# A change to a kernel

A Trainium2 kernel in raw Bass. Each change is traced through the code before it is run; then its result is given, and at the end why.

## The inputs

From the reference program:

~~~python
D_MODEL = 1024
BATCH = 1
SEQ = 1024
DEPTH = 1
A_HEADS = 4
A_QK_DIM = 64
A_WIDTH = A_HEADS * 2 * A_QK_DIM
Q_BLOCK = 128
N_BUCKETS = 32
MAX_DISTANCE = 128
B_HEADS = 4
B_HEAD_DIM = 64
B_WIDTH = B_HEADS * B_HEAD_DIM
B_DECAY_LORA = 64
B_AAA_LORA = 64
B_GATE_LORA = 128
B_LNX_EPS = 64e-5
C_GROUPS = 4
C_GROUP_DIM = 64
C_WIDTH = C_GROUPS * C_GROUP_DIM
CHUNK = 128
A_COLS = 3 * A_WIDTH
B_COLS = 3 * B_WIDTH + B_DECAY_LORA + B_AAA_LORA + B_GATE_LORA
C_COLS = 2 * C_WIDTH
IN_COLS = A_COLS + B_COLS + C_COLS
MIX_WIDTH = A_WIDTH + B_WIDTH + C_WIDTH
N_EXPERTS = 64
TOP_K = 8
N_GROUPS = 8
TOPK_GROUPS = 4
EXPERTS_PER_GROUP = N_EXPERTS // N_GROUPS
D_EXPERT = 256
D_SHARED = 256
ROUTED_SCALE = 2.5
EXPERT_BLOCK = 256
RMS_EPS = 1e-6
kernel_name = 'hybrid_diffattn_rwkv7_gmlp_moe_block'
~~~

The reference program's inputs, by name, type and shape:

~~~text
x: float32 [1, 1024, 1024]
c: float32 [1, 1024]
w_ada: float32 [1, 1024, 6144]
b_ada: float32 [1, 6144]
norm_pre_mix: float32 [1, 1024]
norm_post_mix: float32 [1, 1024]
norm_pre_ffn: float32 [1, 1024]
norm_post_ffn: float32 [1, 1024]
w_in: float32 [1, 1024, 3072]
w_out: float32 [1, 1024, 1024]
rel_bias_table: float32 [32, 4]
diff_lambda: float32 [1, 4, 64]
diff_subln: float32 [1, 128]
rwkv_mu: float32 [1, 1024]
rwkv_w0: float32 [1, 256]
rwkv_w2: float32 [1, 64, 256]
rwkv_a0: float32 [1, 256]
rwkv_a2: float32 [1, 64, 256]
rwkv_g2: float32 [1, 128, 256]
rwkv_k_k: float32 [1, 256]
rwkv_k_a: float32 [1, 256]
rwkv_r_k: float32 [1, 4, 64]
rwkv_lnx_g: float32 [1, 256]
rwkv_lnx_b: float32 [1, 256]
gmlp_ln_g: float32 [1, 256]
gmlp_ln_b: float32 [1, 256]
gmlp_w_s: float32 [1, 4, 128, 128]
gmlp_b_s: float32 [1, 4, 128]
router_w: float32 [1, 1024, 64]
router_bias: float32 [1, 64]
exp_w1: float32 [1, 64, 1024, 256]
exp_w3: float32 [1, 64, 1024, 256]
exp_w2: float32 [1, 64, 256, 1024]
shared_w1: float32 [1, 1024, 256]
shared_w3: float32 [1, 1024, 256]
shared_w2: float32 [1, 256, 1024]
~~~

## The kernel

This version passes the check below. Parts that the changes do not touch are left out, as marked.

~~~python
import concourse.bass as bass
from concourse import mybir
from contextlib import ExitStack
import math
import numpy as np
F32 = mybir.dt.float32
F32R = mybir.dt.float32r
ALU = mybir.AluOpType
ACT = mybir.ActivationFunctionType
AX = mybir.AxisListType
P = 128
D = 1024
S = 1024
NT = S // P
KC = D // P
BANK = 512
# ... lines 17 to 33 left out
        self.eng, self.sem, self.n = eng, sem, 0
# ... lines 35 to 42 left out
def project(nc, io, dr, keep):
# ... lines 44 to 50 left out
    with ExitStack() as ctx:
        sb = lambda n, s, dt=F32: ctx.enter_context(nc.sbuf_tensor(n, s, dt))
        spent = keep["spent"]
        def sem(n):
            spent.append(ctx.enter_context(nc.semaphore(n)))
            return spent[-1]
        hT = [sb(f"hT_{n}", [P, KC, S], F32R) for n in ("high", "low")]
# ... lines 58 to 81 left out
        ident, upper, eps = keep["ident"], keep["upper"], keep["eps"]
# ... lines 83 to 112 left out
        pieces = [slice(2 * i, 2 * i + 2) for i in range(4)]
        block = ctx.enter_context(nc.Block())
        @block.sync
        def _(sp):
            rows = lambda name: io[name][0].rearrange("(n p) -> n p", p=P)
            for at, name, n in ((0, "b_ada", 48), (48, "norm_pre_mix", 8), (56, "norm_post_mix", 8), (64, "norm_pre_ffn", 8),
                                (72, "norm_post_ffn", 8), (80, "c", 8)):
                sp.dma_start(stack[at:at + n, :], rows(name)).then_inc(stack_in, 16)
# ... lines 121 to 125 left out
            def load_group(g):
                for i, k in enumerate(pieces):
                    sp.dma_start(w_raw[g % 2][:, k, :], w_view[:, k, COLS[g]:COLS[g] + BANK]).then_inc(w_in[g % 2][i], 16)
# ... lines 129 to 136 left out
            def store_pb(u):
                sp.wait_ge(proj_read, u + 1)
                g, t = u // UNITS, u % UNITS
                sp.dma_start(dr["pb"][t * P + 1:(t + 1) * P + 1, (g - PB0) * BANK:(g - PB0 + 1) * BANK], pb[u % 2][:]).then_inc(pb_out[u % 2], 16)
# ... lines 141 to 170 left out
            sp.dma_start(mix_mu[:], io["rwkv_mu"][0:1, :].partition_broadcast(P)).then_inc(mu_in, 16)
# ... lines 172 to 176 left out
            sp.dma_start(dr["rows"][0, HALF:].rearrange("(n p) -> n p", p=P), modT[:]).then_inc(rows_out, 16)
# ... lines 178 to 200 left out
        def _(act):
# ... lines 202 to 205 left out
            def split(g, i):
                act.wait_ge(w_in[g % 2][i], g // 2 * 16 + 16)
                act.copy(w_high[g % 2][:, pieces[i], :], w_raw[g % 2][:, pieces[i], :]).then_inc(high_done, 1)
            for b in range(2):
# ... lines 210 to 215 left out
                for k in range(KC):
# ... lines 217 to 220 left out
                    act.activation(hT[0][:, k, b * BANK:(b + 1) * BANK], at[:], ACT.Identity, scale=col, bias=add).then_inc(hT_high, 1)
# ... lines 222 to 227 left out
            def evacuate(u):
# ... lines 229 to 231 left out
                if g == Z:
                    act.copy(z[:, n, :], src[:]).then_inc(proj_read, 1)
                elif g in (PB0, PB1):
                    if u >= PB0 * UNITS + 2:
                        act.wait_ge(pb_out[u % 2], 16 * ((u - PB0 * UNITS) // 2))
                    act.copy(pb[u % 2][:], src[:]).then_inc(proj_read, 1)
                elif g == V:
                    act.copy(keep["v"][:, n, :], src[:]).then_inc(proj_read, 1)
                else:
# ... lines 241 to 247 left out
                    else:
                        act.copy(dst, src[:]).then_inc(proj_read, 1)
# ... lines 250 to 266 left out
        def _(dve):
# ... lines 268 to 299 left out
            def low(g, i):
                dve.wait_ge(high_done, g * 4 + i + 1)
                tt(w_low[g % 2][:, pieces[i], :], w_raw[g % 2][:, pieces[i], :], w_high[g % 2][:, pieces[i], :], ALU.subtract).then_inc(low_done, 1)
            for b in range(2):
                if b:
                    normalize_x(b)
                for k in range(KC):
# ... lines 307 to 314 left out
                    tt(hT[1][:, k, s], whole, hT[0][:, k, s], ALU.subtract).then_inc(hT_low, 1)
# ... lines 316 to 373 left out
            def bias_of(h):
                dve.wait_ge(bias_mm, h + 1)
                step.then(dve.tensor_copy(st[:, 0:1], ps_s[:, 0:1]))
                ts(bias_rows[:, h, :], ps_s[:, 0:3 * P], st[:, 0:1], None, ALU.subtract).then_inc(bias_rows_ready, 1)
# ... lines 378 to 403 left out
        def _(pe):
            mm = pe.matmul
            pe.wait_ge(stack_in, 16 * 6)
            pe.transpose(ps_m[:, 0:88], stack[:], ident[0:88, 0:88]).then_inc(stack_T, 1)
# ... lines 408 to 425 left out
            PASSES = ((0, 0), (0, 1), (1, 0))
            for u in range(6 * UNITS):
# ... lines 428 to 469 left out
                if u == 5 * UNITS + 3:
                    pe.wait_ge(mod_ready, 2)
                    pe.transpose(ps_m[0:4 * KC, P:2 * P], mod[:], ident[:]).then_inc(mod_T, 1)
# ... lines 473 to 483 left out
def attend(nc, io, dr, keep):
    with ExitStack() as ctx:
        sb = lambda n, s: ctx.enter_context(nc.sbuf_tensor(n, s, F32))
        cleared, keep["spent"] = keep["spent"], []
        spent = keep["spent"]
        def sem(n):
            spent.append(ctx.enter_context(nc.semaphore(n)))
            return spent[-1]
        ident, qT, kT, v, bias = keep["ident"], keep["qT"], keep["kT"], keep["v"], keep["bias"]
# ... lines 493 to 496 left out
        aT = [sb(f"attnT{b}", [P, (NT, NT // 2)[b], P]) for b in range(2)]
# ... lines 498 to 521 left out
        def _(sp):
            sp.dma_start(lp[:], io["diff_lambda"].rearrange("l a b -> l (a b)").partition_broadcast(P)).then_inc(consts_in, 16)
            sp.dma_start(gain[:], io["diff_subln"][0:1, :].partition_broadcast(P)).then_inc(consts_in, 16)
# ... lines 525 to 534 left out
        def _(act):
# ... lines 536 to 546 left out
            def copy_half(i, x):
# ... lines 548 to 551 left out
                act.copy(aT[i % 2][:, a:z, :], ps_t[:, 0:(z - a) * P].rearrange("p (a n) -> p a n", n=P)).then_inc(t_read, 1)
# ... lines 553 to 659 left out
SUB = P // 2
# ... lines 661 to 674 left out
def rwkv_constants(nc, io, dr, keep, sp):
    pr = lambda n: io[n][0:1, :].partition_broadcast(P)
    k = keep["rwkv"]
    for dst, src in ((k["wa0"][:, 0:BW], pr("rwkv_w0")), (k["wa0"][:, BW:], pr("rwkv_a0")),
                     (k["k_k"][:], pr("rwkv_k_k")), (k["k_a"][:], pr("rwkv_k_a")),
                     (k["r_k"][:], io["rwkv_r_k"].rearrange("l a b -> l (a b)").partition_broadcast(P)),
# ... lines 681 to 685 left out
def rwkv(nc, io, dr, keep):
    HALF = math.exp(-0.5)
    with ExitStack() as ctx:
        sb = lambda n, s: ctx.enter_context(nc.sbuf_tensor(n, s, F32))
        cleared, keep["spent"] = keep["spent"], []
        spent = keep["spent"]
        def sem(n):
            spent.append(ctx.enter_context(nc.semaphore(n)))
            return spent[-1]
        bank = [ctx.enter_context(nc.psum_tensor(f"bank{n}", [P, BANK], F32)) for n in range(8)]
        ident = keep["ident"]
# ... lines 697 to 727 left out
        half = lambda h: slice(64 * (h % 2), 64 * (h % 2) + 64)
# ... lines 729 to 739 left out
        at_mm = lambda c, k, e: (c * 7 + k) * 2 + e + 1
# ... lines 741 to 797 left out
        def _(act):
# ... lines 799 to 804 left out
            def copy_pow(c, k, e):
                dst = (pow2, pow4, pow8, None, pow2, pow4)[k]
                act.wait_ge(inv_mm, at_mm(c, k, e))
                if k in (2, 5):
                    q = act.copy(dst[:, e, 0], copies(e)[:, 0:2 * SUB].rearrange("p (h n) -> p h n", h=2))
                else:
                    q = act.copy(dst[:, e], copies(e)[:, 0:4 * SUB].rearrange("p (a h n) -> p a h n", a=2, h=2))
                if k == 4:
                    q = act.copy(rhs_half(chunk[c % 2], e), rhs_sums(e))
                q.then_inc(inv_copy, 1)
            def copy_taT(c):
                act.wait_ge(ta_mm, c + 1)
                act.copy(chunk[c % 2].taT[:], pair(bank[7][:, 2 * P:4 * P])).then_inc(taT_ready, 1)
# ... lines 818 to 830 left out
            def copy_ops(c):
                w = chunk[c % 2]
                act.wait_ge(ops_mm, c + 1)
                act.copy(arT_of[c % 3][:], bank[4][:].rearrange("p (a b n) -> p a b n", a=2, b=2))
                act.copy(w.bkT[:], bank[5][:].rearrange("p (a b n) -> p a b n", a=2, b=2)).then_inc(opsT_ready, 1)
            def copy_y(c):
# ... lines 837 to 839 left out
                act.copy(chunk[c % 2].ys[:], bank[7][:, 0:BW]).then_inc(y_copy, 1)
# ... lines 841 to 848 left out
            def new_state(c, u):
# ... lines 850 to 854 left out
                for e in range(2):
                    q = act.copy(new[half(e), :, e, :], Sx[(i + 1) % 2][half(e)])
# ... lines 857 to 862 left out
            def lr_sigmoid(c):
                act.wait_ge(lr_args, c + 1)
                act.copy(chunk[c % 2].lr[:, 0:64], mixed[c][:, 3 * BW + 64:3 * BW + 128])
                sigmoid(chunk[c % 2].lr[:, 64:256], lr_sig)
            def copy_lrT(c):
                act.wait_ge(lr_mm, c + 1)
                act.copy(chunk[c % 2].lrT[:], bank[6][:, 0:2 * P]).then_inc(lrT_ready, 1)
            def copy_gate(c):
# ... lines 871 to 873 left out
                act.copy(gate[c % 6][:], bank[7][:, 0:BW]).then_inc(g_ready, 1)
            def copy_X(c):
# ... lines 876 to 878 left out
                act.copy(chunk[c % 2].rhs[:, 1, :], bank[7][:, BW:2 * BW]).then_inc(X_ready, 1)
# ... lines 880 to 937 left out
        def _(dve):
# ... lines 939 to 948 left out
            def add(c, k, e):
                w = chunk[c % 2]
                dst, src = (w.inv[:, heads(e), :], sums(e)) if k < 4 else (rhs_half(w, e), rhs_sums(e))
                dve.wait_ge(inv_mm, at_mm(c, k, e))
# ... lines 953 to 959 left out
            def lr_values(c):
                w = chunk[c % 2]
                dve.wait_ge(lr_sig, c + 1)
                stt(w.lr[:, 64:128], w.lr[:, 64:128], 2.0, one[:].to_broadcast([P, 64]), ALU.mult, ALU.subtract).then_inc(lr_ready, 1)
# ... lines 964 to 1114 left out
        def _(pe):
# ... lines 1116 to 1178 left out
            def transpose_ta(c):
# ... lines 1180 to 1185 left out
                for a in range(2):
                    q = pe.transpose(bank[7][:, (2 + a) * P:(3 + a) * P], w.rhs[:, 0, a * P:(a + 1) * P], ident[:])
# ... lines 1188 to 1198 left out
            def state(c, u):
                w, ops = chunk[c % 2], operands_of[c % 3]
                pe.wait_ge(U_ready, 2 * c + u + 1)
                for a in range(2):
                    o = [bank[6][half(e), 2 * P + a * BD:2 * P + (a + 1) * BD] for e in range(2)]
# ... lines 1204 to 1224 left out
            def transpose_ops(c):
                w, ops = chunk[c % 2], operands_of[c % 3]
                pe.wait_ge(operands, c + 1)
                for a in range(2):
                    for x in range(2):
                        o = slice((2 * a + x) * P, (2 * a + x + 1) * P)
                        src = w.rhs[:, 0, a * P:(a + 1) * P] if x == 0 else ops[:, 0, a * P:(a + 1) * P]
                        pe.transpose(bank[4][:, o], src, ident[:])
                        q = pe.transpose(bank[5][:, o], ops[:, 1 + x, a * P:(a + 1) * P], ident[:])
                q.then_inc(ops_mm, 1)
            def grams(c):
                w = chunk[c % 2]
                pe.wait_ge(opsT_ready, c + 1)
                for a in range(2):
                    for x in range(2):
                        at = (2 * a + x) * P
                        for u in range(2):
                            for e in range(2):
                                q = mm(bank[4 + e][sub(u), at:at + P], w.bkT[half(e), a, x, sub(u)], arT_of[c % 3][half(e), a, :, sub(u)], start=True, stop=True)
                q.then_inc(gram_mm, 1)
            def A(c):
                w = chunk[c % 2]
                pe.wait_ge(masked, c + 1)
                for a in range(2):
                    for u in range(2):
                        for e in range(2):
                            q = mm(bank[4 + e][sub(u), a * SUB:(a + 1) * SUB], arT_of[c % 3][half(e), a, 0, sub(u)], w.bkT[half(e), a, 0, sub(u)], start=True, stop=True)
# ... lines 1252 to 1263 left out
            def transpose_lr(c):
# ... lines 1265 to 1270 left out
                for n in range(2):
                    q = pe.transpose(bank[6][:, n * P:(n + 1) * P], w.lr[:, n * P:(n + 1) * P], ident[:])
# ... lines 1273 to 1329 left out
E, F, TOP_K, NG, TOPK_GROUPS = 64, 256, 8, 8, 4
EG = E // NG
FC = F // P
ROUTED_SCALE = 2.5
BLOCKS = E + (S * TOP_K - E) // P
NB = BLOCKS + 6
# ... lines 1336 to 1342 stand in the diff
    def __init__(self, sb, bank, j):
        f = lambda n, *s: sb(f"{n}{j}", [P, *s])
        self.t0, self.t1, self.p0, self.p1 = bank[4 * j:4 * j + 4]
        self.ym, self.x, self.x2, self.h2, self.ysh = (f(n, D) for n in ("ymix_tile", "x_in", "x2_tile", "h2_tile", "y_shared"))
        self.yT, self.h2T = f("ymixT", KC, P), f("h2T", KC, P)
        self.sq = f("squares", D)
# ... lines 1349 to 1354 left out
        self.dest = sb(f"list_dest{j}", [P, TOP_K], mybir.dt.int32)
        self.sg, self.acts, self.aT = f("sh_sig", F), f("sh_act", F), f("sh_actT", FC, P)
def norm_route(nc, io, dr, keep):
    with ExitStack() as ctx:
        sb = lambda n, s, dt=F32: ctx.enter_context(nc.sbuf_tensor(n, s, dt))
        sem = lambda n: ctx.enter_context(nc.semaphore(n))
# ... lines 1361 to 1366 stand in the diff
        e_bias = sb("router_bias", [P, E])
        ones, strict, before = sb("ones", [P, P]), sb("strict", [P, P]), sb("group_before", [P, NG, NG])
        ids, list_at = sb("ids", [P, NT]), sb("list_at", [P, E])
        lane = [RouteLane(sb, bank, 0)]
        assert nc.sbuf_base + 3 * D * 4 == YMIX_AT
        lane.append(RouteLane(sb, bank, 1))
# ... lines 1373 to 1377 left out
        ps_a, ps_b, ps_c = lane[0].t0, lane[0].t1, lane[1].t0
# ... lines 1379 to 1392 left out
        row_of = lambda n: dr["rows"][:, n * D:(n + 1) * D].partition_broadcast(P)
        kp = lambda x: x.rearrange("(k p) n -> p k n", p=P)
        rows = lambda t: slice(t * P, (t + 1) * P)
# ... lines 1396 to 1398 left out
        def _(sp):
            load_y = lambda t: sp.dma_start(lane[t % 2].ym[:], dr["ymix"][rows(t), :]).then_inc(ym_in[t % 2], 16)
            load_x = lambda t: sp.dma_start(lane[t % 2].x[:], io["x"][0][rows(t), :]).then_inc(x_in[t % 2], 16)
            for t in range(2):
                load_x(t)
            for dst, src in ((post[:], row_of(2)), (scale[:], row_of(4)), (shift[:], row_of(3)),
                             (e_bias[:], io["router_bias"][0:1, :].partition_broadcast(P)),
                             (ones[:], io["c_ones"]), (strict[:], io["c_strict"]), (before[:], io["c_before"]),
                             (ids[:], io["c_ids"]), (list_at[:], io["c_list_at"].partition_broadcast(P)),
                             (thr[:], io["c_thresholds"]), (iota_b[:], io["c_iota_b"].partition_broadcast(P)),
# ... lines 1409 to 1424 left out
            for r in range(-1, NT + 2):
# ... lines 1426 to 1428 left out
                if r + 1 < NT:
                    t = r + 1
                    sp.wait_ge(x2_done, t + 1)
                    sp.dma_start(dr["x2"][rows(t), :], lane[t % 2].x2[:]).then_inc(x2_out[t % 2], 16)
# ... lines 1433 to 1435 left out
                    sp.dma_start(dr["h2"][rows(t), 0:D], lane[t % 2].h2[:]).then_inc(h2_out[t % 2], 16)
                if r >= 2:
                    t = r - 2
                    sp.wait_ge(ysh_done, 2 * t + 2)
                    sp.dma_start(dr["acc"][rows(t), :], lane[t % 2].ysh[:]).then_inc(acc_out[t % 2], 16)
# ... lines 1441 to 1444 left out
        def _(pool):
# ... lines 1446 to 1450 left out
            for t in range(NT):
                w = lane[t % 2]
                pool.wait_ge(pos_done, t + 1)
                pool.dma_start(dr["h2"][rows(t), D:], w.wt[:]).then_inc(W_out[t % 2], 16)
                for n in range(TOP_K):
                    pool.indirect_dma_start(flat, bass.IndirectOffsetOnAxis(ap=w.dest[:, n:n + 1], axis=0), ids[:, t:t + 1], None).then_inc(lists_out[t % 2], 16)
# ... lines 1457 to 1459 left out
            pool.indirect_dma_start(list_rows[:], None, dr["lists"], bass.IndirectOffsetOnAxis(ap=row[:], axis=0)).then_inc(rows_in, 16)
# ... lines 1461 to 1464 left out
            for n in range(3):
                pool.wait_ge(idx_ready, n + 1)
                pool.indirect_dma_start(keep["xg"][n][:], None, dr["h2"], bass.IndirectOffsetOnAxis(ap=idx[n][:], axis=0),
                                         bounds_check=S - 1, oob_is_err=False).then_inc(keep["xg_in"][n], 16)
        @block.scalar
        def _(act):
# ... lines 1471 to 1473 left out
            def y_copy(t):
# ... lines 1475 to 1478 left out
                act.copy(w.yT[:, 0:4, :], k4(w.t0[:]))
                act.copy(w.yT[:, 4:8, :], k4(w.t1[:])).then_inc(yT_done, 1)
            def y_norm(t):
                w = lane[t % 2]
                act.wait_ge(proj_mm, t + 1)
                act.activation(w.sq[:, 0:BANK], w.p0[:], ACT.Square, accum_out=w.st[:, 0:1])
                act.activation(w.sq[:, BANK:], w.p1[:], ACT.Square, accum_out=w.st[:, 1:2]).then_inc(sq_done, 1)
# ... lines 1486 to 1494 left out
            def h_copy(t):
# ... lines 1496 to 1499 left out
                act.copy(w.h2T[:, 0:4, :], k4(w.t0[:]))
                act.copy(w.h2T[:, 4:8, :], k4(w.t1[:])).then_inc(h2T_done, 1)
            def shared_sig(t):
                w = lane[t % 2]
                act.wait_ge(arg_done, t + 1)
                step.then(act.activation(w.sg[:], w.sg[:], ACT.Exp, scale=-1.0))
                step.then(act.activation(w.sg[:], w.sg[:], ACT.Ln, bias=ones[:, 0:1]))
                act.activation(w.sg[:], w.sg[:], ACT.Exp, scale=-1.0).then_inc(sig_done, 1)
# ... lines 1508 to 1511 left out
            def shared_out(t):
# ... lines 1513 to 1517 left out
                for n, src in enumerate((w.p0, w.p1)):
                    act.wait_ge(down_mm, 2 * t + n + 1)
                    act.copy(w.ysh[:, n * BANK:(n + 1) * BANK], src[:]).then_inc(ysh_done, 1)
# ... lines 1521 to 1538 left out
        def _(dve):
# ... lines 1540 to 1543 left out
            def x_rows(t):
# ... lines 1545 to 1552 left out
                stt(w.x2[:, 0:BANK], w.p0[:], w.st[:, 4:5], post[:, 0:BANK], ALU.mult, ALU.mult)
                stt(w.x2[:, BANK:], w.p1[:], w.st[:, 4:5], post[:, BANK:], ALU.mult, ALU.mult).then_inc(xn_done, 1)
# ... lines 1555 to 1567 left out
            def shared_arg(t):
                w = lane[t % 2]
                dve.wait_ge(up_mm, t + 1)
                ts(w.sg[:], w.p1[:, 0:F], -80.0, None, ALU.max).then_inc(arg_done, 1)
            def shared_act(t):
# ... lines 1573 to 1576 left out
                step.then(tt(w.sg[:], w.sg[:], w.p1[:, 0:F], ALU.mult))
                tt(w.acts[:], w.sg[:], w.p1[:, F:2 * F], ALU.mult).then_inc(act_done, 1)
            def copy_act(t):
# ... lines 1580 to 1583 left out
                dve.tensor_copy(w.aT[:], w.p0[:, F:2 * F].rearrange("p (k n) -> p k n", k=FC)).then_inc(aT_done, 1)
# ... lines 1585 to 1631 left out
            def block_counts():
                dve.wait_ge(sched_mm, 1)
                step.then(dve.tensor_copy(cnt[:], ps_a[0:E, 0:1]))
# ... lines 1635 to 1641 left out
            def block_rows():
                dve.wait_ge(sched_mm, 3)
                step.then(stt(row_f[:], ps_b[:, 2 * E:2 * E + 1], float(LISTS), iota_c[:], ALU.mult, ALU.add))
                step.then(tt(row_f[:], row_f[:], ps_b[:, 2 * E + 1:2 * E + 2], ALU.subtract))
                ts(row[:], row_f[:], float(E * LISTS), None, ALU.min).then_inc(row_ready, 1)
                e_raw, slot = (ps_a[:, n * NB:(n + 1) * NB] for n in range(2))
                ts(tab[0:1, 0, :], e_raw[0:1, :], E - 1.0, None, ALU.min)
                dve.tensor_copy(tab[0:1, 1, :], slot[0:1, :])
                dve.tensor_copy(tab[0:1, 2, 0:E], ps_b[0:1, E:2 * E])
                ts(tab[0:1, 3, 0:E], ps_b[0:1, E:2 * E], 4.0, None, ALU.mult)
# ... lines 1652 to 1685 left out
        def _(pe):
            mm = pe.matmul
            def transpose_y(t):
# ... lines 1689 to 1695 left out
                for k in range(KC):
                    q = pe.transpose((w.t0, w.t1)[k // 4][:, (k % 4) * P:(k % 4 + 1) * P], w.ym[:, k * P:(k + 1) * P], ident[:])
                q.then_inc(yT_mm, 1)
            def project(t):
# ... lines 1700 to 1703 left out
                for n in range(2):
                    if t >= 4:
                        pe.wait_ge(ysh_done, 2 * (t - 4) + n + 1)
                    for k in range(KC):
                        q = mm((w.p0, w.p1)[n][:], w.yT[:, k, :], w_out[:, k, n * BANK:(n + 1) * BANK], start=(k == 0), stop=(k == KC - 1))
                q.then_inc(proj_mm, 1)
            def up(t, half):
                w = lane[t % 2]
                if half == 0:
# ... lines 1713 to 1716 left out
                for k in range(half * KC // 2, (half + 1) * KC // 2):
                    q = mm(w.p1[:].rearrange("p (a n) -> p a n", a=2), w.h2T[:, k, :], ws13[:, :, k, :], start=(k == 0), stop=(k == KC - 1))
                if half:
                    q.then_inc(up_mm, 1)
            def transpose_h(t):
# ... lines 1722 to 1728 left out
                for k in range(KC):
                    q = pe.transpose((w.t0, w.t1)[k // 4][:, (k % 4) * P:(k % 4 + 1) * P], w.h2[:, k * P:(k + 1) * P], ident[:])
# ... lines 1731 to 1745 left out
            def transpose_act(t):
                w = lane[t % 2]
                pe.wait_ge(act_done, t + 1)
                for k in range(FC):
                    q = pe.transpose(w.p0[:, F + k * P:F + (k + 1) * P], w.acts[:, k * P:(k + 1) * P], ident[:])
                q.then_inc(aT_mm, 1)
            def down(t):
                w = lane[t % 2]
                pe.wait_ge(aT_done, t + 1)
                for n in range(2):
                    for k in range(FC):
                        q = mm((w.p0, w.p1)[n][:], w.aT[:, k, :], ws2[:, k, n * BANK:(n + 1) * BANK], start=(k == 0), stop=(k == FC - 1))
# ... lines 1758 to 1761 left out
            for r in range(NT + 2):
# ... lines 1763 to 1773 left out
                if r == NT:
                    pe.wait_ge(pos_done, NT)
                    mm(ps_a[0:E, 0:1], seen[:], ones[:, 0:1], start=True, stop=True).then_inc(sched_mm, 1)
                if r == NT + 1:
                    pe.wait_ge(sched_ends, 1)
                    mm(ps_b[:, E:2 * E], nbc[:], upper[0:E, 0:E], start=True, stop=True)
                    mm(ps_a[:, 0:NB], ones[0:E, :], ind[:], start=True, stop=True)
                    mm(ps_b[:, 2 * E:2 * E + 1], ind[:, 0:P], ones[0:E, 0:1], start=True, stop=True)
                    mm(ps_b[:, 2 * E + 1:2 * E + 2], ind[:, 0:P], nblk[:], start=True, stop=True)
                    mm(ps_a[:, NB:2 * NB], slot_step[:], ind[:], start=True, stop=True).then_inc(sched_mm, 1)
# ... lines 1784 to 1791 left out
                if r == NT + 1:
                    pe.wait_ge(rows_in, 16)
                    pe.transpose(ps_c[:, 0:P], list_rows[:], ident[:]).then_inc(rows_T, 1)
# ... lines 1795 to 1801 left out
def experts(nc, io, dr, keep):
    I32 = mybir.dt.int32
    DE = D + E
    with ExitStack() as ctx:
        sb = lambda n, s, dt=F32: ctx.enter_context(nc.sbuf_tensor(n, s, dt))
        sem = lambda n: ctx.enter_context(nc.semaphore(n))
        pt = lambda n: ctx.enter_context(nc.psum_tensor(n, [P, BANK], F32))
        ident, tab, lists = keep["ident"], keep["tab"], keep["list_ids"]
        raw = keep["w_experts"]
        w13 = raw[:, :, 0:2 * KC * F].rearrange("p s (a k f) -> p s a k f", a=2, k=KC)
        w2 = raw[:, :, 2 * KC * F:].rearrange("p s (k d) -> p s k d", k=FC)
        w13_s = [[sb(f"w13_{n}{j}", [P, 2, KC, F], F32R) for n in ("high", "low")] for j in range(2)]
# ... lines 1814 to 1832 stand in the diff
                             "at_mm", "aT_ready", "dn_mm", "y_ready", "e_y_out", "e_y_free"))
        TURNS = (BLOCKS + 3) // 4
        block = ctx.enter_context(nc.Block())
        def n_blocks(eng):
            return eng.value_load(tab[0:1, 2, E - 1:E], min_val=E, max_val=BLOCKS)
        def entry(eng, which, n, hi):
            return eng.value_load(tab[0:1, which, bass.ds(n, 1)], min_val=0, max_val=hi)
        @block.sync
        def _(sp):
            def load(e, s, turn, after):
                if after is not None:
                    sp.wait_ge(w_low, sp.value_load(tab[0:1, 3, bass.ds(after, 1)], min_val=4, max_val=4 * BLOCKS))
                if after is not None or s >= PREFETCHED:
                    load_up(sp, io, keep, e, s)
                if after is not None or s:
                    before = (s - 1) % SLOTS
                    sp.wait_ge(w2_in[before], turn * 32 + (32 if s else 0))
                    sp.sem_inc(w2_ready, 1)
                if after is not None:
                    sp.wait_ge(dn_mm, sp.value_load(tab[0:1, 2, bass.ds(after, 1)], min_val=1, max_val=BLOCKS) + 1)
                if after is not None or s >= PREFETCHED:
                    load_down(sp, io, keep, e, s)
                sp.wait_ge(w13_in[s], turn * 128 + 128)
                sp.sem_inc(w13_ready, 1)
            for s in range(SLOTS):
                load(s, s, 0, None)
            with sp.Fori(1, E // SLOTS) as i:
                for s in range(SLOTS):
# ... lines 1861 to 1871 stand in the diff
            pool.sem_inc(y_free, 1)
            def gather(n, j):
                pool.wait_ge(idx_ready, n + 1)
                pool.sem_inc(held, 1)
                pool.indirect_dma_start(xg[j][:], None, dr["h2"], bass.IndirectOffsetOnAxis(ap=idx[j][:], axis=0),
                                         bounds_check=S - 1, oob_is_err=False).then_inc(xg_in[j], 16)
            for j in range(2):
                pool.wait_ge(acc_out[j], 8 * NT)
            with pool.Fori(0, TURNS) as i:
                with pool.If(nb > i * 4):
                    for j in range(4):
# ... lines 1883 to 1891 left out
                        pool.indirect_dma_start(dr["acc"], bass.IndirectOffsetOnAxis(ap=sidx[j % 2][:], axis=0), y[j % 2][:], None,
                                                bounds_check=S - 1, oob_is_err=False, compute_op=ALU.add).then_inc(y_out, 16)
            pool.wait_ge(y_out, (nb + 3) // 4 * 64)
        @block.scalar
        def _(act):
            nb = n_blocks(act)
            act.sem_inc(y_ready, 1)
            def x_copy(n):
# ... lines 1900 to 1944 stand in the diff
                dve.tensor_tensor(xT[1][:, 4:8, :], ps_x[1][:].rearrange("p (k n) -> p k n", k=4), xT[0][:, 4:8, :], ALU.subtract).then_inc(x_low, 1)
                dve.tensor_copy(wslot[j][:], xg[j][:, bass.ds(entry(dve, 0, n, E - 1) + D, 1)]).then_inc(xw_ready, 1)
# ... lines 1947 to 1956 stand in the diff
                with dve.If(nb > i * 4):
                    for j in range(4):
# ... lines 1959 to 1970 stand in the diff
        @block.tensor
        def _(pe):
            nb = n_blocks(pe)
            pe.sem_inc(dn_mm, 1)
            def x_transpose(n, j, turn):
                pe.wait_ge(xg_in[j], turn * 16 + 16)
                for k in range(KC):
                    q = pe.transpose(ps_x[k // 4][:, (k % 4) * P:(k % 4 + 1) * P], xg[j][:, 0:D].rearrange("p (c k) -> p k c", k=KC)[:, k, :], ident[:])
                q.then_inc(x_mm, 1)
            def up(n, par):
                pe.wait_ge(w_low, n * 4 + 4)
                pe.wait_ge(x_low, n + 1)
                for k in range(KC):
                    for m, (a, z) in enumerate(PASSES):
                        q = pe.matmul(ps_h[:].rearrange("p (a n) -> p a n", a=2), xT[a][:, k, :], w13_s[par][z][:, :, k, :],
                                      start=(k == 0 and m == 0), stop=(k == KC - 1 and m == 2))
                q.then_inc(up_mm, 1)
            x_transpose(0, 0, 0)
            up(0, 0)
            x_transpose(1, 1, 0)
            with pe.Fori(0, TURNS) as i:
                with pe.If(nb > i * 4):
                    for j in range(4):
# ... lines 1994 to 2000 stand in the diff
                        e, w = entry(pe, 0, b, E - 1), entry(pe, 1, b, SLOTS - 1)
                        pe.wait_ge(w2_ready, e + 1)
# ... lines 2003 to 2011 stand in the diff
    for which, name in enumerate(("exp_w1", "exp_w3")):
        view = io[name][0].rearrange("e (p k) f -> e p k f", p=P)[bass.ds(e, 1)].squeeze(0)
        for quarter in range(4):
            k = slice(quarter * KC // 4, (quarter + 1) * KC // 4)
            eng.dma_start(w13[:, which, k], view[:, k, :]).then_inc(keep["w13_in"][s], 16)
def load_down(eng, io, keep, e, s):
    w2 = keep["w_experts"][:, s, 2 * KC * F:].rearrange("p (k d) -> p k d", k=FC)
    view = io["exp_w2"][0].rearrange("e (p k) d -> e p k d", p=P)[bass.ds(e, 1)].squeeze(0)
    for half in range(FC):
        eng.dma_start(w2[:, half], view[:, half, :]).then_inc(keep["w2_in"][s], 16)
def finish(nc, io, dr, keep, out):
    with ExitStack() as ctx:
        sb = lambda n, s: ctx.enter_context(nc.sbuf_tensor(n, s, F32))
        sem = lambda n: ctx.enter_context(nc.semaphore(n))
        post = keep["post2"]
# ... lines 2027 to 2051 left out
        def _(dve):
            step = Steps(dve, dve_step)
            dve.wait_ge(keep["post_in"], 16)
# ... lines 2055 to 2064 left out
def constants():
# ... lines 2066 to 2071 left out
    half = s // SUB == t // SUB
    sub = lambda x: x[:, 0:SUB] | x[:, SUB:P]
    block = s // 16 == t // 16
    masks = [lower & block, half & lower & ~block, upper & block, s == t]
    return {
# ... lines 2077 to 2079 left out
        "c_mask4": f(np.stack([sub(half & x) for x in (upper, s <= t, upper, s <= t)], 1)),
        "c_masks": f(np.stack([sub(x) for x in masks], 1)),
        "c_cum": f(-math.exp(-0.5) * (half & (s <= t))),
# ... lines 2083 to 2087 left out
        "c_slot_step": f(np.broadcast_to([[(e + 1) % SLOTS - e % SLOTS] for e in range(E)], (E, P))),
# ... lines 2089 to 2096 left out
def build(nc, io, out, dr):
    with ExitStack() as ctx:
        sb = lambda n, s: ctx.enter_context(nc.sbuf_tensor(n, s, F32))
        keep = {"spent": [], "ident": sb("ident", [P, P]), "upper": sb("upper", [P, P]), "eps": sb("eps", [P, 4])}
        consts_in = ctx.enter_context(nc.semaphore("masks_in"))
        eps_done = ctx.enter_context(nc.semaphore("eps_done"))
        with nc.Block() as block:
            @block.sync
            def _(sp):
                sp.dma_start(keep["ident"][:], io["c_ident"]).then_inc(consts_in, 16)
# ... lines 2107 to 2114 left out
        with ExitStack() as qkv:
            for n, s in (("qT", [P, AH, S]), ("kT", [P, AH, S]), ("v", [P, NT, AW])):
                keep[n] = qkv.enter_context(nc.sbuf_tensor(n, s, F32))
            keep["bias"] = nc.alloc_sbuf_tensor_at("bias", [P, AH, 2 * P], F32, offset=BIAS_AT)
            project(nc, io, dr, keep)
            keep["rwkv_in"] = ctx.enter_context(nc.semaphore("rwkv_in"))
            at, keep["rwkv"] = RWKV_AT, {}
            for n, s in (("wa0", [P, 2 * BW]), ("k_k", [P, BW]), ("k_a", [P, BW]), ("r_k", [P, BW]), ("lnx_g", [P, BW]),
                         ("lnx_b", [P, BW]), ("wa2", [P, 2 * BW]), ("g2", [P, BW]), ("mask4", [P, 4, SUB]), ("masks", [P, 4, SUB]), ("cum_m", [P, P]),
                         ("halves_m", [P, 2])):
                keep["rwkv"][n] = nc.alloc_sbuf_tensor_at(n, s, F32, offset=at)
                at += 4 * math.prod(s[1:])
            keep["mixed"] = [nc.alloc_sbuf_tensor_at(f"p_mixed{j}", [P, B_COLS], F32, offset=MIXED_AT + j * B_COLS * 4) for j in range(NT)]
# ... lines 2128 to 2130 left out
        keep["tab"] = ctx.enter_context(nc.sbuf_tensor("tab", [1, 4, NB], mybir.dt.int32))
        keep["ym_in"] = [ctx.enter_context(nc.semaphore(f"ymix_in{j}")) for j in range(2)]
        keep["ymix_first"] = [nc.alloc_sbuf_tensor_at(f"ymix_first{j}", [P, D], F32, offset=YMIX_AT + j * D * 4) for j in range(2)]
        keep["idx_ready"] = ctx.enter_context(nc.semaphore("idx_ready"))
        keep["idx"] = [ctx.enter_context(nc.sbuf_tensor(f"idx{j}", [P, 1], mybir.dt.int32)) for j in range(4)]
        keep["xg_in"], keep["acc_out"] = ([ctx.enter_context(nc.semaphore(f"{n}{j}")) for j in range(m)] for n, m in (("xg_in", 4), ("acc_out", 2)))
        keep["xg"] = [nc.alloc_sbuf_tensor_at(f"gathered{j}", [P, D + E], F32, offset=XG_AT + j * (D + E) * 4) for j in range(4)]
        for n in ("w13_in", "w2_in"):
# ... lines 2139 to 2151 stand in the diff
DUMP = ["rows", "pb", "ymix", "x2", "h2", "acc", "out_x"]
_INS = ['x', 'c', 'w_ada', 'b_ada', 'norm_pre_mix', 'norm_post_mix', 'norm_pre_ffn', 'norm_post_ffn',
        'w_in', 'w_out', 'rel_bias_table', 'diff_lambda', 'diff_subln', 'rwkv_mu', 'rwkv_w0', 'rwkv_w2', 'rwkv_a0', 'rwkv_a2',
        'rwkv_g2', 'rwkv_k_k', 'rwkv_k_a', 'rwkv_r_k', 'rwkv_lnx_g', 'rwkv_lnx_b', 'gmlp_ln_g', 'gmlp_ln_b', 'gmlp_w_s', 'gmlp_b_s',
        'router_w', 'router_bias', 'exp_w1', 'exp_w3', 'exp_w2', 'shared_w1', 'shared_w3', 'shared_w2']
def kernel(**inputs):
# ... lines 2158 to 2161 left out
    for name, a in [(n, np.ascontiguousarray(inputs[n])) for n in _INS] + list(constants().items()):
        arrays[f"in_{name}"] = a
        io[name] = nc.dram_tensor(f"in_{name}", a.shape, mybir.dt.from_np(a.dtype), kind="ExternalInput").ap()
    out = nc.dram_tensor("out_x", (1, S, D), F32, kind="ExternalOutput").ap()
    dr = {
        "rows": nc.dram_tensor("rows", (1, 6 * D), F32).ap(),
        "pb": nc.dram_tensor("pb", (S + 1, B_COLS), F32).ap(),
        "mixed": nc.dram_tensor("mixed", (S, B_COLS), F32).ap(),
        "bias_by_dist": nc.dram_tensor("bias_by_dist", (AH, P, 3 * P), F32).ap(),
        "x2": nc.dram_tensor("x2", (S, D), F32).ap(),
        "h2": nc.dram_tensor("h2", (S + P, D + E), F32).ap(),
        "lists": nc.dram_tensor("lists", (E * LISTS + 1, P), F32).ap(),
        "acc": nc.dram_tensor("acc", (S + P, D), F32).ap(),
        "ymix": nc.dram_tensor("ymix", (S, D), F32).ap(),
# ... lines 2176 to 2179 left out
~~~

## The check

Each version is built for the chip and then run in the instruction-level simulator with its race detector on. The run must end, and the outputs must be finite and agree with the reference within bounds. A version can fail by a data race, a semaphore race, a deadlock, NaN or inf, wrong values, a read of memory that it has not written, or a refusal by the build. The simulator fills memory that was never written with NaN and refuses most reads of bytes that still belong to an earlier tile.

## Change 1, to the kernel above

~~~diff
--- before.py
+++ after.py
@@ -1336,7 +1336,7 @@
 SLOTS, PREFETCHED = 4, 2
 MIXED_AT = 111 * 1024
 YMIX_AT = 165504
-W_OUT_AT, RWKV_AT, BIAS_AT, XG_AT = 191 * 1024, 171 * 1024, 202 * 1024, 196 * 1024
+W_OUT_AT, RWKV_AT, BIAS_AT, XG_AT = 191 * 1024, 171 * 1024, 202 * 1024, 197 * 1024 - 64
 LISTS = S // P
 DROP = -3.0e38
 class RouteLane:
@@ -1361,6 +1361,7 @@
         cleared = keep["spent"]
         bank = [ctx.enter_context(nc.psum_tensor(f"rbank{n}", [P, BANK], F32)) for n in range(8)]
         ident, upper, w_out, seen, tab, lists = (keep[n] for n in ("ident", "upper", "w_out", "seen", "tab", "list_ids"))
+        sb("spare", [P, D])
         w_r = sb("router_w", [P, KC, E])
         ws13, ws2 = sb("shared_w13", [P, 2, KC, F]), sb("shared_w2", [P, FC, D])
         post, scale, shift = sb("post_scale", [P, D]), sb("scale2", [P, D]), sb("shift2", [P, D])
@@ -1814,19 +1815,25 @@
         wslot = [sb(f"slot_w{j}", [P, 1]) for j in range(4)]
         sidx = [sb(f"scatter_idx{j}", [P, 1], I32) for j in range(2)]
         y = [sb(f"y_rows{j}", [P, D]) for j in range(2)]
-        sg, acts, aT = sb("silu_g", [P, F]), sb("act", [P, F]), sb("actT", [P, FC, P])
+        sg, aT = sb("act", [P, F]), sb("actT", [P, P])
+        aT_s = [sb(f"actT_{n}", [P, P], F32R) for n in ("high", "low")]
+        w2_low = sb("w2_low", [P, 2, BANK], F32R)
+        w2_high = [sb("w2_high0", [P, BANK], F32R)]
         assert nc.sbuf_base <= XG_AT
         sb("gathered", [P, (XG_AT - nc.sbuf_base) // 4 + 4 * DE])
         idx, xg, acc_out = keep["idx"], keep["xg"], keep["acc_out"]
         xT = [sb(f"xT_{n}", [P, KC, P], F32R) for n in ("high", "low")]
+        w2_high.append(sb("w2_high1", [P, BANK], F32R))
+        w2_s = [[w2_high[n][:], w2_low[:, n]] for n in range(2)]
         PASSES = ((0, 0), (0, 1), (1, 0))
         PIECES = [(which, slice(half * KC // 2, (half + 1) * KC // 2)) for which in range(2) for half in range(2)]
         ps_x, ps_y = [pt(f"ps_x{n}") for n in range(2)], [pt(f"ps_y{n}") for n in range(2)]
-        ps_h, ps_a = pt("ps_h"), pt("ps_a")
+        ps_h, ps_a = pt("ps_h"), [pt(f"ps_a{k}") for k in range(FC)]
         held = sem("held")
         w13_in, w2_in = keep["w13_in"], keep["w2_in"]
         w13_ready, w2_ready, dve_step = sem("w13_ready"), sem("w2_ready"), sem("e_dve_step")
         w_high, w_low, x_low = sem("w_high"), sem("w_low"), sem("x_low")
+        aT_high, d_high, d_low = sem("aT_high"), sem("w2_high"), sem("w2_low")
         xg_in, idx_ready = keep["xg_in"], keep["idx_ready"]
         x_mm, x_copied, xw_ready, up_mm, silu_done, act_ready, at_mm, aT_ready, dn_mm, y_ready, y_out, y_free = (
             sem(n) for n in ("x_mm", "x_copied", "xw_ready", "up_mm", "silu_done", "act_ready",
@@ -1861,11 +1868,12 @@
                     load(i * SLOTS + s, s, i, i * SLOTS + s - SLOTS)
             sp.wait_ge(w2_in[SLOTS - 1], E // SLOTS * 32)
             sp.sem_inc(w2_ready, 1)
-            sp.dma_start(keep["post2"][:], dr["rows"][:, 5 * D:6 * D].partition_broadcast(P)).then_inc(keep["post_in"], 16)
             for half in range(2):
                 sp.wait_ge(w_low, sp.value_load(tab[0:1, 3, E - SLOTS + 1 + half:E - SLOTS + 2 + half], min_val=4, max_val=4 * BLOCKS))
                 for t in range(4 * half, 4 * half + 4):
                     sp.dma_start(keep["x2"][half][:, t % 4, :], dr["x2"][t * P:(t + 1) * P, :]).then_inc(keep["x2_in"][half], 16)
+            sp.wait_ge(dn_mm, sp.value_load(tab[0:1, 2, E - SLOTS + 1:E - SLOTS + 2], min_val=1, max_val=BLOCKS) + 1)
+            sp.dma_start(keep["post2"][:], dr["rows"][:, 5 * D:6 * D].partition_broadcast(P)).then_inc(keep["post_in"], 16)
         @block.gpsimd
         def _(pool):
             nb = n_blocks(pool)
@@ -1900,45 +1908,65 @@
                 act.wait_ge(x_mm, n + 1)
                 act.copy(xT[0][:, 0:4, :], ps_x[0][:].rearrange("p (k n) -> p k n", k=4))
                 act.copy(xT[0][:, 4:8, :], ps_x[1][:].rearrange("p (k n) -> p k n", k=4)).then_inc(x_copied, 1)
-            def split(n, par):
+            def split(n, par, pieces):
                 e, w = entry(act, 0, n, E - 1), entry(act, 1, n, SLOTS - 1)
                 act.wait_ge(w13_ready, e + 1)
-                for which, k in PIECES:
+                for which, k in pieces:
                     act.copy(w13_s[par][0][:, which, k], w13[:, bass.ds(w, 1), which, k].squeeze(1)).then_inc(w_high, 1)
+            def down_operands(n):
+                act.wait_ge(at_mm, n + 1)
+                act.copy(aT_s[0][:], ps_a[1][:, 0:P]).then_inc(aT_high, 1)
+                e, w = entry(act, 0, n, E - 1), entry(act, 1, n, SLOTS - 1)
+                act.wait_ge(w2_ready, e + 1)
+                for half in range(2):
+                    act.copy(w2_s[half][0], w2[:, bass.ds(w, 1), 1, half * BANK:(half + 1) * BANK].squeeze(1)).then_inc(d_high, 1)
             def silu(n):
                 act.wait_ge(up_mm, n + 1)
                 act.activation(sg[:], ps_h[:, 0:F], ACT.Silu).then_inc(silu_done, 1)
             act.wait_ge(acc_out[0], 8 * NT)
-            split(0, 0)
+            split(0, 0, PIECES)
             x_copy(0)
             act.wait_ge(acc_out[1], 8 * NT)
-            split(1, 1)
+            split(1, 1, PIECES)
             silu(0)
             x_copy(1)
+            split(2, 0, PIECES[:2])
+            down_operands(0)
             with act.Fori(0, TURNS) as i:
                 with act.If(nb > i * 4):
                     for j in range(4):
                         b = i * 4 + j
-                        split(b + 2, j % 2)
+                        split(b + 2, j % 2, PIECES[2:])
                         act.wait_ge(act_ready, b + 1)
                         silu(b + 1)
                         x_copy(b + 2)
+                        split(b + 3, (j + 1) % 2, PIECES[:2])
                         act.wait_ge(y_free, b + 1)
                         act.wait_ge(dn_mm, b + 2)
                         act.copy(y[j % 2][:, 0:BANK], ps_y[0][:])
                         act.copy(y[j % 2][:, BANK:], ps_y[1][:]).then_inc(y_ready, 1)
+                        down_operands(b + 1)
         @block.vector
         def _(dve):
             step = Steps(dve, dve_step)
             nb = n_blocks(dve)
             def index(n, j):
                 dve.tensor_copy(idx[j][:], lists[:, bass.ds(n, 1)]).then_inc(idx_ready, 1)
-            def split_rest(n, par):
+            def split_rest(n, par, pieces):
                 w = entry(dve, 1, n, SLOTS - 1)
-                for m, (which, k) in enumerate(PIECES):
+                for m in pieces:
+                    which, k = PIECES[m]
                     dve.wait_ge(w_high, n * 4 + m + 1)
                     dve.tensor_tensor(w13_s[par][1][:, which, k], w13[:, bass.ds(w, 1), which, k].squeeze(1),
                                       w13_s[par][0][:, which, k], ALU.subtract).then_inc(w_low, 1)
+            def down_rest(n):
+                w = entry(dve, 1, n, SLOTS - 1)
+                dve.wait_ge(aT_high, n + 1)
+                dve.tensor_tensor(aT_s[1][:], ps_a[1][:, 0:P], aT_s[0][:], ALU.subtract).then_inc(aT_ready, 1)
+                for half in range(2):
+                    dve.wait_ge(d_high, n * 2 + half + 1)
+                    dve.tensor_tensor(w2_s[half][1], w2[:, bass.ds(w, 1), 1, half * BANK:(half + 1) * BANK].squeeze(1), w2_s[half][0],
+                                      ALU.subtract).then_inc(d_low, 1)
             def x_rest(n, j):
                 dve.wait_ge(x_copied, n + 1)
                 dve.tensor_tensor(xT[1][:, 0:4, :], ps_x[0][:].rearrange("p (k n) -> p k n", k=4), xT[0][:, 0:4, :], ALU.subtract)
@@ -1947,10 +1975,10 @@
             def activate(n, j):
                 dve.wait_ge(silu_done, n + 1)
                 dve.wait_ge(xw_ready, n + 1)
-                dve.scalar_tensor_tensor(acts[:], sg[:], wslot[j][:], ps_h[:, F:2 * F], ALU.mult, ALU.mult).then_inc(act_ready, 1)
-            split_rest(0, 0)
+                dve.scalar_tensor_tensor(sg[:], sg[:], wslot[j][:], ps_h[:, F:2 * F], ALU.mult, ALU.mult).then_inc(act_ready, 1)
+            split_rest(0, 0, (0, 1, 2, 3))
             x_rest(0, 0)
-            split_rest(1, 1)
+            split_rest(1, 1, (0, 1, 2, 3))
             activate(0, 0)
             x_rest(1, 1)
             with dve.Fori(0, TURNS) as i:
@@ -1959,12 +1987,14 @@
                         b = i * 4 + j
                         dve.wait_ge(at_mm, b + 1)
                         dve.wait_ge(dn_mm, b + 1)
-                        dve.tensor_copy(aT[:], ps_a[:, 0:F].rearrange("p (k n) -> p k n", k=FC)).then_inc(aT_ready, 1)
+                        dve.tensor_copy(aT[:], ps_a[0][:, 0:P])
                         dve.wait_ge(y_free, b + 1)
                         dve.wait_ge(idx_ready, b + 1)
                         step.then(dve.tensor_copy(sidx[j % 2][:], idx[j][:]))
                         index(b + 4, j)
-                        split_rest(b + 2, j % 2)
+                        split_rest(b + 2, j % 2, (0, 1))
+                        down_rest(b)
+                        split_rest(b + 2, j % 2, (2, 3))
                         activate(b + 1, (j + 1) % 4)
                         x_rest(b + 2, (j + 2) % 4)
                     step.restart()
@@ -1994,7 +2024,7 @@
                         b = i * 4 + j
                         pe.wait_ge(act_ready, b + 1)
                         for k in range(FC):
-                            q = pe.transpose(ps_a[:, k * P:(k + 1) * P], acts[:].rearrange("p (c k) -> p k c", k=FC)[:, k, :], ident[:])
+                            q = pe.transpose(ps_a[k][:, 0:P], sg[:].rearrange("p (c k) -> p k c", k=FC)[:, k, :], ident[:])
                         q.then_inc(at_mm, 1)
                         up(b + 1, (j + 1) % 2)
                         x_transpose(b + 2, (j + 2) % 4, i + (j + 2) // 4)
@@ -2003,9 +2033,11 @@
                         pe.wait_ge(aT_ready, b + 1)
                         pe.wait_ge(y_ready, b + 1)
                         for n in range(2):
-                            for k in range(FC):
-                                q = pe.matmul(ps_y[n][:], aT[:, k, :], w2[:, bass.ds(w, 1), k, n * BANK:(n + 1) * BANK].squeeze(1),
-                                              start=(k == 0), stop=(k == FC - 1))
+                            pe.matmul(ps_y[n][:], aT[:], w2[:, bass.ds(w, 1), 0, n * BANK:(n + 1) * BANK].squeeze(1), start=True, stop=False)
+                        for n in range(2):
+                            pe.wait_ge(d_low, b * 2 + n + 1)
+                            for m, (a, z) in enumerate(PASSES):
+                                q = pe.matmul(ps_y[n][:], aT_s[a][:], w2_s[n][z], start=False, stop=(m == 2))
                         q.then_inc(dn_mm, 1)
 def load_up(eng, io, keep, e, s):
     w13 = keep["w_experts"][:, s, 0:2 * KC * F].rearrange("p (a k f) -> p a k f", a=2, k=KC)
@@ -2139,13 +2171,13 @@
             keep[n] = [ctx.enter_context(nc.semaphore(f"{n}{s}")) for s in range(SLOTS)]
         keep["w_out"] = nc.alloc_sbuf_tensor_at("w_out", [P, KC, D], F32, offset=W_OUT_AT)
         rwkv(nc, io, dr, keep)
-        keep["post2"] = sb("post2", [P, D])
         keep["post_in"], keep["x2_in"] = ctx.enter_context(nc.semaphore("post_in")), [ctx.enter_context(nc.semaphore(f"x2_kept_in{n}")) for n in range(2)]
         slots_at = (nc.sbuf_base + 31) // 32 * 32
         keep["w_experts"] = nc.alloc_sbuf_tensor_at("w_experts", [P, SLOTS, 3 * KC * F], F32, offset=slots_at)
         with nc.sbuf_tensor("w_prefetched", [P, PREFETCHED, 3 * KC * F], F32):
             norm_route(nc, io, dr, keep)
         with nc.sbuf_tensor("w_slots", [P, SLOTS, 3 * KC * F], F32):
+            keep["post2"] = nc.alloc_sbuf_tensor_at("post2", [P, D], F32, offset=slots_at + (3 * KC + 2 * KC) * F * 4)
             keep["x2"] = [nc.alloc_sbuf_tensor_at(f"x2_kept{half}", [P, 4, D], F32, offset=slots_at + (1 + half) * 3 * KC * F * 4) for half in range(2)]
             experts(nc, io, dr, keep)
             finish(nc, io, dr, keep, out)
~~~

### Trace

1. The hunks, in order.
- `XG_AT` moves from 200704 to 201664.
- `norm_route` gains `spare`, [P, D], 4096 bytes.
- `experts` drops `acts`, shrinks `aT`, and adds `aT_s`, `w2_low` and two `w2_high`. `ps_a` becomes two banks. Semaphores `aT_high`, `d_high` and `d_low` are new.
- Sync loads `post2` last, behind a `dn_mm` wait.
- Scalar: `split` takes pieces; `down_operands` is new, in the prologue and at the end of each trip.
- Vector: `split_rest` takes pieces, `down_rest` is new, and `activate` writes `sg` in place.
- Tensor: transposes read `sg` into `ps_a[k]`; the down product is one F32 pass for k=0 and three F32R passes for k=1.
- `post2` moves into slot 1 of `w_experts`.

2. Space. `gathered` ends at 201664 + 4·1088·4 = 219072. `xT` adds 8192, giving 227264, and `w2_high1` adds 2048, giving 229312. The 224 KiB end is 229376, so at most 64 bytes remain. Below `XG_AT` the growth is −1024 − 512 + 1024 + 4096 + 2048 = 5632, less 4096 for the departed `post2`, so 1536 against 960 more room. The base is not printed, so whether `assert nc.sbuf_base <= XG_AT` holds cannot be formed. `spare` puts back the 4096 bytes that the `YMIX_AT` assert counts. PSUM holds 2 + 2 + 1 + 2 = 7 banks of 8.

3. Does `post2` overwrite live weights? A slot is 24576 bytes. `post2` sits at 24576 + 16384, which is the k=0 half of w2 in slot 1, just behind the 16384 bytes of `x2_kept0`. The last user of slot 1 is expert 61. The wait is `dn_mm >= tab[2, 61] + 1`, and `dn_mm` starts at 1, so every down product through expert 61 is finished. Padding blocks take slot 64 % 4 = 0 from the summed `slot_step`, so they do not touch slot 1. This is ordered.

4. `sg` now carries the activated rows that the Tensor engine transposes. Can `silu(b + 1)` overwrite them early? Its explicit wait, `act.wait_ge(act_ready, b + 1)`, covers only the Vector write. However, `down_operands(b)` ran before it on the same queue and waited `at_mm >= b + 1`. Also `up_mm >= b + 2` is posted after those transposes, and the Trainium skill's TensorE page says matmuls complete in program order. The overwrite is held off.

5. `w13_s` parity. `split(b + 3, (j + 1) % 2, PIECES[:2])` writes the set that `up(b + 1)` reads. It follows `silu(b + 1)`, which waited `up_mm >= b + 2`, so that read is over. In the prologue `split(2, 0, ...)` follows `silu(0)`, behind `up(0)`. `w_high` rises in order: after the prologue it is 4 + 4 + 2 = 10, trip 0 brings 12 then 14, and Vector waits 9, 10, 11, 12 for block 2. These counts agree.

6. The new down operands. `aT` is rewritten behind `dn_mm >= b + 1`, after the product of block b−1. `aT_s[0]` and the high halves are rewritten by `down_operands(b + 1)` after `dn_mm >= b + 2`. `d_low` is awaited at 2b+1 and 2b+2, matching two increments a block. `aT_ready` rides on the `down_rest` subtract, which follows the `aT` copy on the same Vector queue, described as strict FIFO. Scalar reads bank `ps_a[1]` while Vector reads `ps_a[0]`; Vector takes `ps_a[1]` only after `aT_high`. The next transposes wait `act_ready >= b + 2`, issued after `down_rest(b)`. The two accumulation groups of `ps_y` lie in different banks. Nothing fails here.

7. Can the weight loader lock with the new Scalar waits? `split(b + 3)` needs `w13_ready` for expert e, whose load waits for expert e−4. Each expert has at least one block (`nb` is at least `E`), so the blocks through e−4 number at most b, and `dn_mm >= b + 1` was already met in trip b−1. `w2_ready` for block b+1 needs even older blocks. Middle trips flow.

8. Running `down_operands` by trip: its first line is `act.wait_ge(at_mm, n + 1)`. Who feeds `at_mm`? Only `q.then_inc(at_mm, 1)` after the transposes inside `pe.If(nb > i * 4)`, once per b.
- Prologue, n = 0: needs 1. Tensor posts it at b = 0, after `activate(0, 0)`. Met.
- b = 0, n = 1: needs 2. Tensor starts b = 1 once Vector has done `activate(1, 1)` in its trip 0, which needs `silu(1)`, issued earlier in the same Scalar trip. Met.
- A middle trip, b = 40: needs 42, posted by Tensor at b = 41. Met.

9. Last trip. Let T = ceil(nb / 4). The bodies run for b = 0 to 4T − 1, on every engine alike. At b = 4T − 1 Scalar copies y, posts `y_ready`, and then calls `down_operands(4T)`, which waits `at_mm >= 4T + 1`. With nb = 96, T = 24, the wait is for 97 while the loop posts 96.

10. Is there an extra increment of `at_mm` elsewhere? The Tensor prologue is `pe.sem_inc(dn_mm, 1)`, `x_transpose(0, 0, 0)`, `up(0, 0)`, `x_transpose(1, 1, 0)`; none posts `at_mm`. After the loop's `q.then_inc(dn_mm, 1)` the next line is `def load_up`, so no closing transpose exists. The next turn does not help: its body is skipped where `nb <= i * 4`, and with T = 32 the loop is over. Even with nb a multiple of 4 the wait is one too high.

11. Do the other look-aheads share this fault? `silu(b + 1)` needs `up_mm` 4T + 1, and Tensor does issue `up(b + 1)`: 1 + 4T. `x_copy(b + 2)` needs 4T + 2, and the prologue's two plus 4T give that. `dn_mm >= b + 2` is 4T + 1, met by the initial 1 plus 4T. `split(b + 3)` waits only on loads. So `down_operands` alone reads ahead of something Tensor never issues.

12. Weighing. The memory orders traced in steps 3 to 7 hold, and the space sum fits as far as it can be formed. The wait of step 9 is met by no schedule and no input, since T cancels out: Scalar stays at `at_mm >= 4T + 1` and the block never closes. The forecast is a hang at the end of the expert loop.

Verdict before the run: it deadlocks (chance of passing: 4 in 100).

### Result

The version deadlocked.

~~~text
DeadlockException: Deadlock detected!
simulate(): machine quiescent with 6 timeline(s) still parked — deadlock:
  The program has branches, so an instruction said to be still to come may never run.
  Core 0: ACT is stuck at I-11130 (TensorCopy, kernel.py:1918): at_mm (Sem190) is 96 and must be >= 97. Everything found on this core that adds to it has run; PE I-12295 (Matmult, kernel.py:2027) is the last in program order.
  Core 0: DVE is stuck at I-12412 (EventSemaphore, just before kernel.py:2089): barrier_Pool_Activation_PE_DVE_SP_release (Sem97) is 0 and must be >= 1. PL I-12417 (EventSemaphore) would add 4, but comes 1 instruction after I-12416, where PL is stuck; 1 more instruction would add to it.
  Core 0: SP is stuck at I-12414 (EventSemaphore, just before kernel.py:2069): barrier_Pool_Activation_PE_DVE_SP_release (Sem97) is 0 and must be >= 1. PL I-12417 (EventSemaphore) would add 4, but comes 1 instruction after I-12416, where PL is stuck; 1 more instruction would add to it.
  Core 0: PE is stuck at I-12410 (EventSemaphore): barrier_Pool_Activation_PE_DVE_SP_release (Sem97) is 0 and must be >= 1. PL I-12417 (EventSemaphore) would add 4, but comes 1 instruction after I-12416, where PL is stuck; 1 more instruction would add to it.
  Core 0: PL is stuck at I-12416 (EventSemaphore): barrier_Pool_Activation_PE_DVE_SP_gather (Sem96) is 3 and must be >= 4. ACT I-12407 (Drain, just before kernel.py:482) would add 1, but comes 16 instructions after I-11130, where ACT is stuck; 4 more instructions would add to it.
~~~

## Trying a fix

Step 9 found it: ACT, stuck at the `aT_s[0]` copy behind `at_mm` 96 against 97, is `down_operands(4T)` with T = 24. The repair can issue exactly one call per posted transpose; calling `down_operands(b)` first in trip b keeps Scalar's order and drops only the surplus call.

~~~diff
--- before.py
+++ after.py
@@ -1932,9 +1932,9 @@
             x_copy(1)
             split(2, 0, PIECES[:2])
-            down_operands(0)
             with act.Fori(0, TURNS) as i:
                 with act.If(nb > i * 4):
                     for j in range(4):
                         b = i * 4 + j
+                        down_operands(b)
                         split(b + 2, j % 2, PIECES[2:])
                         act.wait_ge(act_ready, b + 1)
@@ -1946,5 +1946,4 @@
                         act.copy(y[j % 2][:, 0:BANK], ps_y[0][:])
                         act.copy(y[j % 2][:, BANK:], ps_y[1][:]).then_inc(y_ready, 1)
-                        down_operands(b + 1)
         @block.vector
         def _(dve):
~~~

Scalar now runs `down_operands` for blocks 0 to 4T − 1, and its largest wait is `at_mm >= 4T`, which Tensor posts. The sequence is otherwise unchanged, so the guards on `sg`, `aT_s` and `w2_high` stay, and no space is added. The other engines had already reached the barrier. The remaining risk is `finish`, not run before: it reads `post2` and `x2_kept` from their places in the weight slots, and the values are unchecked so far. Chance of passing: 90 in 100.

The patched version passed the check.

The pass confirms that the run ends with no race reported and with outputs within bounds, so `finish` and the relocated `post2` also hold there; the patched version was not run on a chip. The patch cures the fault: Scalar issues the same calls in the same order, less the surplus one, and gives up no part of the change. No other printed place needs mending. That `finish` reads `x2_kept` rests on left-out lines.

## Why change 1 failed

The rule is a count: a wait may ask only for what its producers post in all, before, inside or after the loop, without themselves depending on that wait. `at_mm` rises once per block in Tensor's loop, and no prologue or closing step adds to it. A chip would hang too (not run): the Trainium skill's page on debugging hangs names an unsatisfiable semaphore wait as a cause. In the printed lines of the kernel before the change, only Vector waited on `at_mm`, for `b + 1` inside its own trip.

The trace in hindsight. The forecast was right. Step 9 decided it, with step 10 ruling out a stray increment. Step 2 left the `XG_AT` assert open, since the SBUF base is not printed; the program was built and ran, so it holds. Step 3 rested on left-out lines for what `tab` row 2 and the padding slots hold, and step 7 for one block per expert. The pass of the patched version bears these out for the simulator's input, as it does the memory orders of steps 3 to 6.

To carry over. When a prologue call and a one-ahead call at the loop's end replace a per-trip step, compare the last trip's wait with the producer's total. Here Scalar's other look-ahead waits on Tensor, for `up_mm`, `x_mm` and `dn_mm`, had their extra increments from Tensor's prologue; `split` waits only on loads, and `at_mm` had no extra increment.
